# A change to a kernel

A Trainium2 kernel in raw Bass. Each change is traced through the code before it is run; then its result is given, and at the end why.

## The inputs

From the reference program:

~~~python
D_MODEL = 2048
BATCH = 1
SEQ = 256
DEPTH = 2
MIX_WIDTH = D_MODEL
MLSTM_WIDTH = MIX_WIDTH // 2
MLSTM_HEADS = 4
MLSTM_DV = MLSTM_WIDTH // MLSTM_HEADS
MLSTM_DK = MLSTM_DV // 2
MLSTM_CHUNK = 64
POOL_WIDTH = MIX_WIDTH - MLSTM_WIDTH
POOL_WINDOWS = (2, 4, 8, 16)
POOL_GROUP = POOL_WIDTH // len(POOL_WINDOWS)
EVEN_SIZES = (MLSTM_HEADS * MLSTM_DK, MLSTM_HEADS * MLSTM_DK, MLSTM_WIDTH, MLSTM_WIDTH, MLSTM_HEADS, MLSTM_HEADS, POOL_WIDTH)
EVEN_IN = sum(EVEN_SIZES)
GLA_HEADS = 4
GLA_DK_TOTAL = D_MODEL // 2
GLA_DV_TOTAL = D_MODEL
GLA_DK = GLA_DK_TOTAL // GLA_HEADS
GLA_DV = GLA_DV_TOTAL // GLA_HEADS
GLA_GATE_RANK = 16
GLA_TAU = 16.0
GLA_CHUNK = 32
ODD_SIZES = (GLA_DK_TOTAL, GLA_DK_TOTAL, GLA_DV_TOTAL, GLA_DV_TOTAL, GLA_GATE_RANK)
ODD_IN = sum(ODD_SIZES)
PEER_KEYS = 128
PEER_EXPERTS = PEER_KEYS * PEER_KEYS
PEER_HEADS = 8
PEER_QDIM = 256
PEER_HALF = PEER_QDIM // 2
PEER_TOPK = 16
PEER_BLOCK = 128
N_EVEN = (DEPTH + 1) // 2
N_ODD = DEPTH // 2
def setup_inputs(seed: int = 0) -> dict:
    key = jax.random.key(seed)
    ks = jax.random.split(key, 21)
    f32 = jnp.float32
    def nrm(k, shape, std):
        return jax.random.normal(k, shape, f32) * std
    def gain(k, shape):
        return 1.0 + 0.02 * jax.random.normal(k, shape, f32)
    return {
        'x': jax.random.normal(ks[0], (BATCH, SEQ, D_MODEL), f32),
        'e_norm': gain(ks[1], (N_EVEN, D_MODEL)),
        'e_w_in': nrm(ks[2], (N_EVEN, D_MODEL, EVEN_IN), D_MODEL ** -0.5),
        'e_b_igate': nrm(ks[3], (N_EVEN, MLSTM_HEADS), 0.1),
        'e_b_fgate': 3.0 + nrm(ks[4], (N_EVEN, MLSTM_HEADS), 0.5),
        'e_head_gain': gain(ks[5], (N_EVEN, MLSTM_WIDTH)),
        'e_w_pool': nrm(ks[6], (N_EVEN, len(POOL_WINDOWS), POOL_GROUP, POOL_GROUP), POOL_GROUP ** -0.5),
        'e_pool_scale': gain(ks[7], (N_EVEN, POOL_WIDTH)),
        'e_w_out': nrm(ks[8], (N_EVEN, MIX_WIDTH, D_MODEL), MIX_WIDTH ** -0.5),
        'o_norm': gain(ks[9], (N_ODD, D_MODEL)),
        'o_w_in': nrm(ks[10], (N_ODD, D_MODEL, ODD_IN), D_MODEL ** -0.5),
        'o_w_gate': nrm(ks[11], (N_ODD, GLA_GATE_RANK, GLA_DK_TOTAL), GLA_GATE_RANK ** -0.5),
        'o_b_gate': nrm(ks[12], (N_ODD, GLA_DK_TOTAL), 0.1),
        'o_head_gain': gain(ks[13], (N_ODD, GLA_DV_TOTAL)),
        'o_w_out': nrm(ks[14], (N_ODD, GLA_DV_TOTAL, D_MODEL), GLA_DV_TOTAL ** -0.5),
        'f_norm': gain(ks[15], (DEPTH, D_MODEL)),
        'f_w_q': nrm(ks[16], (DEPTH, D_MODEL, PEER_HEADS * PEER_QDIM), D_MODEL ** -0.5),
        'f_sub_keys': nrm(ks[17], (DEPTH, PEER_HEADS, 2, PEER_KEYS, PEER_HALF), PEER_HALF ** -0.5),
        'f_u': nrm(ks[18], (DEPTH, PEER_EXPERTS, D_MODEL), D_MODEL ** -0.5),
        'f_v': nrm(ks[19], (DEPTH, PEER_EXPERTS, D_MODEL), PEER_HEADS ** -0.5),
        'final_norm': gain(ks[20], (D_MODEL,)),
    }
def setup_inputs(seed=0):
    import zlib
    import numpy as np
    out = dict(_drawn_inputs(seed))
    spreads = {}
    factors = {'e_b_igate': 200.0, 'o_head_gain': 28.488, 'final_norm': 23.652}
    for name, (base, spread) in spreads.items():
        noise = np.random.default_rng([zlib.crc32(name.encode()), seed]).standard_normal(out[name].shape)
        drawn = base * np.exp(spread * noise) if base else spread * noise
        out[name] = jnp.asarray(drawn.astype(out[name].dtype))
    for name, factor in factors.items():
        out[name] = (out[name] * factor).astype(out[name].dtype)
    return out
~~~

## The kernel

This version passes the check below. Parts that the changes do not touch are left out, as marked.

~~~python
from contextlib import ExitStack
import concourse.bass as bass
import numpy as np
from concourse import mybir
F32 = mybir.dt.float32
F32R = mybir.dt.float32r
BF16 = mybir.dt.bfloat16
U32 = mybir.dt.uint32
ALU = mybir.AluOpType
ACT = mybir.ActivationFunctionType
AX = mybir.AxisListType
P = 128
D = 2048
T = 256
TB = T // P
KB = D // P
# ... lines 17 to 25 left out
N_KEYS = 128
HEADS = 8
TOPK = 16
ITEMS = TB * HEADS
DIRECT = N_KEYS // 2
SC_TOKENS = 16
SC_TURNS = T // SC_TOKENS
# ... lines 33 to 38 stand in the diff
RING = 4
HELD = 3
NEG = -1e30
PHASES = [("qk", 0, 16), ("v", 0, 16), ("p", 0, 16), ("o", 0, 16), ("out", 0, 32), ("wq", 0, 32),
          ("u", 0, 256), ("vt", 0, 256),
          ("qk", 1, 32), ("r", 1, 32), ("v", 1, 32), ("out", 1, 32), ("wq", 1, 32),
          ("u", 1, 256), ("vt", 1, 256)]
SLAB0, _n = {}, 0
for _name, _layer, _k in PHASES:
    SLAB0[_name, _layer] = _n
# ... lines 49 to 57 left out
XT, HT = 0, 4096
# ... lines 59 to 66 left out
F_GAIN, F_SCALED, F_OUT = 8192, 10240, 12288
K_QS, K_TK, K_SC, K_KEYS = 20480, 20992, 24576, 30720
def decoder_kernel(nc, x_in, dense0, dense1, u0, u1, v_tab, keys, gains, last_gain, gates_in, w_pool, inv_count,
                   w_glow, w_gate, out):
    ctx = ExitStack()
    with ctx:
        def sb(name, shape, dt=F32):
            return ctx.enter_context(nc.sbuf_tensor(name, shape, dt))
        def S(name):
            return ctx.enter_context(nc.semaphore(name))
        spill = nc.dram_tensor("x_spill", (P, TB * D), F32).ap()
        big = sb("big", [P, 32768])
        act_hi_t = sb("act_hi_t", [P, KB, T], F32R)
        act_lo_t = sb("act_lo_t", [P, KB, T], F32R)
# ... lines 81 to 91 left out
        epst = sb("epst", [P, 1])
# ... lines 93 to 107 left out
        small = sb("small", [P, 16])
# ... lines 109 to 111 left out
        ps = ctx.enter_context(nc.psum_tensor("ps", [P, 8, 512], F32))
        s_x = [S(f"s_x{c}") for c in range(4)]
        s_landed = [S(f"s_landed{s}") for s in range(RING)]
        s_gain = S("s_gain")
        s_consts = S("s_consts")
        s_spill = S("s_spill")
        s_reload = S("s_reload")
# ... lines 119 to 121 left out
        s_lo = S("s_lo")
        s_used = S("s_used")
# ... lines 124 to 126 left out
        s_xadd = S("s_xadd")
# ... lines 128 to 135 left out
        s_scaled = S("s_scaled")
        s_last_gain = S("s_last_gain")
# ... lines 138 to 179 left out
        s_sc = S("s_sc")
# ... lines 181 to 187 left out
        s_hot2 = S("s_hot2")
        s_hot_free = S("s_hot_free")
        s_ones = S("s_ones")
        s_gelu = S("s_gelu")
        s_mix = S("s_mix")
# ... lines 193 to 198 stand in the diff
            a = big[:, o:o + n]
            return a if k is None else a.rearrange("p (k t) -> p k t", k=k)
        def pool_bank(j):
            return ps[:, (5, 6, 7, 2)[j // 2], T * (j % 2):T * (j % 2) + T]
        SCORES_AT, OUTPUTS_AT = (0, 1, 3, 5), (2, 4, 6, 7)
# ... lines 204 to 207 left out
        GLA_AT = 1
# ... lines 209 to 236 left out
        def xs(tb, c):
            return at(XT + D * tb + 512 * c, 512)
        def rows_added(k, n):
            return 8 * (k - 1) + n
        CHUNKS = KB // 2
        FILL = {("h", 0): 0, ("y", 0): 1, ("k", 0): 2, ("h", 1): 3, ("y", 1): 4, ("k", 1): 5}
        block = ctx.enter_context(nc.Block())
        @block.sync
        def _(sp):
            for c in range(4):
                sp.dma_start(at(XT + 1024 * c, 1024), x_in[:, c // 2, 1024 * (c % 2):1024 * (c % 2 + 1)]).then_inc(s_x[c], 16)
            sp.dma_start(gain[:, :], gains).then_inc(s_gain, 16)
            def load(slot, n, src, wait=True):
                if wait:
                    sp.wait_ge(s_used, n - (RING - 1))
# ... lines 252 to 282 left out
        def _(pool):
# ... lines 284 to 324 left out
            pool.memset(credit[:, :], 0.0).then_inc(s_g, 4)
            pool.wait_ge(s_g, 4)
            pool.memset(credit[:, :], 0.0).then_inc(s_sc, 1)
            pool.wait_ge(s_sc, 1)
            pool.memset(credit[:, :], 0.0).then_inc(s_sc_ps, 1)
            def whole(fill):
                for c in range(CHUNKS):
                    pool.wait_ge(s_alo, KB * fill + 2 * c + 2)
                    pool.tensor_tensor(at(HT + 512 * c, 512, 2), act_hi_t[:, 2 * c:2 * c + 2, :].bitcast(F32),
                                       act_lo_t[:, 2 * c:2 * c + 2, :].bitcast(F32), ALU.add).then_inc(s_h, 1)
# ... lines 335 to 343 left out
            for g in range(4):
# ... lines 345 to 348 left out
                pool.tensor_tensor(pt, src, pt, ALU.subtract).then_inc(s_mixed, 1)
            def exponents():
# ... lines 351 to 354 left out
                pool.tensor_tensor(at(O_QE, 2048).rearrange("p (g t) -> p g t", t=G_SUB), b3,
                                   b3[:, :, mid:mid + 1].broadcast_to([P, 128, G_SUB]), ALU.subtract).then_inc(s_karg, 1)
                for g in range(T // G_SUB):
                    s0, n = g // G_PER * P, G_SUB * (g % G_PER + 1)
                    ref = G_SUB * g + mid
                    if g == 2:
                        for o, t in ((O_QX, P), (O_KX, 0)):
                            pool.tensor_tensor(at(o, 1024, 8), b8[:, :, t:t + P],
                                               b8[:, :, P - 1:P].broadcast_to([P, 8, P]), ALU.subtract).then_inc(s_karg, 1)
                    if g >= KE_BUFS:
                        pool.wait_ge(s_att_ps, att_count(g - KE_BUFS))
                    pool.tensor_tensor(ke_buf(g)[:, :, 0:n], b8[:, :, s0:s0 + n],
                                       b8[:, :, ref:ref + 1].broadcast_to([P, 8, n]), ALU.subtract).then_inc(s_karg, 1)
            for layer in range(2):
                if layer == 1:
                    whole(FILL["h", 1])
                    exponents()
                pool.wait_ge(s_xadd, rows_added(2 * layer + 1, 8))
                for c in range(PIECES):
                    pool.wait_ge(s_used, SLAB0["wq", layer] + 3 * c + 1)
                    pool.dma_start(spill[:, PIECE * c:PIECE * (c + 1)], at(XT + PIECE * c, PIECE)).then_inc(s_spill, 16)
# ... lines 376 to 387 stand in the diff
                    pool.dma_start(big[0:G_RANK, O_WGATE:O_WGATE + 1024], w_gate).then_inc(s_consts, 16)
                    pool.dma_start(at(K_KEYS, 2048), keys[1]).then_inc(s_keys, 16)
        @block.scalar
        def _(act):
            pending = [None]
# ... lines 393 to 397 left out
            def hi(slot, n):
                act.wait_ge(s_landed[slot], (n // RING + 1) * 16 if isinstance(n, int) else (n - slot) * 4 + 16)
                act.activation(w_hi[:, slot, :], w_raw[:, slot, :], ACT.Copy).then_inc(s_hi, 1)
# ... lines 401 to 410 left out
            def stream(name, layer, nblocks, evac, after=None):
# ... lines 412 to 428 left out
                def last():
# ... lines 430 to 434 left out
            def block_to(name, layer, o, func=ACT.Copy, width=T, skip=0, scale=1.0, hi_part=None):
                n0 = SLAB0[name, layer]
                turnwise = [0]
                def evac(b):
# ... lines 439 to 445 left out
                    act.wait_ge(s_used, b * 2 + (n0 + 2))
                    act.activation(dst, bank(par, T), func, scale=scale).then_inc(s_evac, 1)
                return evac
            def v_groups(layer, ngroups, o, row):
                n0 = SLAB0["v", layer]
                for g in range(ngroups):
# ... lines 452 to 459 left out
                    def evac(g=g):
                        act.wait_ge(s_used, n0 + 8 * g + 8)
                        for tb in range(TB):
                            act.activation(at(o + row * tb + 512 * g, 512), bank(3 + 2 * (g % 2) + tb),
                                           ACT.Copy).then_inc(s_vevac, 1)
                    pending[0] = evac
            def square(k, n):
                tb, c = ROWS[k][n]
                if k == 0:
                    act.wait_ge(s_x[2 * tb + c // 2], 16)
                else:
                    act.wait_ge(s_xadd, rows_added(k, n + 1))
                i = 4 * tb + c
                act.activation(at(HT + 512 * i, 512), xs(tb, c), ACT.Square,
                               accum_out=ssq[:, i:i + 1]).then_inc(s_square, 1)
            def deviation(k, tb):
                act.wait_ge(s_msum, TB * k + tb + 1)
                act.activation(root[:, tb:tb + 1], msum[:, tb:tb + 1], ACT.Sqrt, bias=epst[:, 0:1],
                               scale=1.0 / D).then_inc(s_root, 1)
            def deviations(k, n0=0):
                for n in range(n0, FIRST_DONE[k]):
                    square(k, n)
                deviation(k, 0)
# ... lines 483 to 490 stand in the diff
                                   scale=gain[:, G_NORM[k] + j:G_NORM[k] + j + 1]).then_inc(s_ahi, 1)
            def norm(k, n0):
                hi(0, n0)
                hi(1, n0 + 1)
                turned_hi(k)
                hi(2, n0 + 2)
                hi(3, n0 + 3)
            def out_squares(layer):
# ... lines 499 to 504 stand in the diff
                deviations(k, 6)
            def next_two(name, layer, b):
                n = SLAB0[name, layer] + 2 * b + 4
                hi(n % RING, n)
                hi((n + 1) % RING, n + 1)
            def chunk_hi(c):
# ... lines 511 to 519 stand in the diff
                act.wait_ge(s_grow, 1)
                chain(act.activation(rows(2), rows(1), ACT.Exp, scale=-1.0))
                act.activation(rows(2), rows(2), ACT.Ln, bias=1.0).then_inc(s_grow_act, 1)
                act.wait_ge(s_rows, 1)
                act.activation(rows(5), rows(1), ACT.Exp, scale=-1.0).then_inc(s_floor, 1)
# ... lines 525 to 545 left out
                beside = {b: (lambda h=h: exponentials(h)) for h, b in enumerate(SCORES_AT)}
# ... lines 547 to 552 left out
                beside = {0: squares, 1: roots, 4: lambda: pooled(range(4)), 5: lambda: pooled(range(4, 8))}
# ... lines 554 to 559 left out
                act.wait_ge(s_used, SLAB0["out", 0] - 1)
                for c in range(CHUNKS // 2):
                    chunk_hi(c)
                evac(7)
                for h in range(M_HEADS):
                    act.wait_ge(s_y, h + 1)
                    chunk_hi(CHUNKS // 2 + h)
# ... lines 567 to 573 stand in the diff
                    act.activation(big[0:G_RANK, O_GLT:O_GLT + T], ps[0:G_RANK, 7, 0:T], ACT.Copy).then_inc(s_gl, 1)
                def o_root(h):
                    act.wait_ge(s_ssq_ps, 2 + h + 1)
                    act.activation(at(O_B + T * h, T), o_sum(h), ACT.Sqrt, bias=epst[:, 0:1],
                                   scale=1.0 / G_DV).then_inc(s_hstd, 1)
# ... lines 579 to 596 left out
                beside = {1: gl_copy, 5: decay_exp, 6: decay_ln, 13: q_exp}
# ... lines 598 to 609 left out
                def v_evac(g):
                    act.wait_ge(s_used, SLAB0["v", 1] + 8 * g + 8)
                    for tb in range(TB):
                        act.activation(at(O_V + 2048 * tb + 512 * g, 512), bank(V_BANKS[g % 2][tb]),
                                       ACT.Copy).then_inc(s_vevac, 1)
                def o_evac(h):
                    act.wait_ge(s_o_ps, h + 1)
                    act.activation(at(O_KE + 1024 * h, 1024), banks(O_BANK, 2), ACT.Square).then_inc(s_osq, 1)
                    act.activation(at(HT + 1024 * h, 1024), banks(O_BANK, 2), ACT.Copy).then_inc(s_o, 1)
                act.wait_ge(s_evac, BLOCK0["out", 1])
                for g in range(G_HEADS):
                    for q in range(8):
                        if g and q == 0:
                            v_evac(g - 1)
                        if g == G_HEADS - 1 and q == 6:
                            act.wait_ge(s_used, SLAB0["out", 1] - 2)
# ... lines 626 to 644 left out
            def experts(layer):
                norm(2 * layer + 1, SLAB0["wq", layer])
                qbase = SLAB0["wq", layer]
# ... lines 648 to 676 left out
                ubase = SLAB0["u", layer]
                def ge(b, par, first=False):
                    act.wait_ge(s_used, b * 2 + (ubase + 2))
                    dst = at(b * T, T) if isinstance(b, int) else big[:, bass.ds(b * T, T)]
                    act.activation(dst, bank(par, T), ACT.Gelu).then_inc(s_evac, 1)
                act.wait_ge(s_spill, 16 * PIECES * (layer + 1))
# ... lines 683 to 697 left out
                def inside(b, par):
                    act.wait_ge(s_used, b * 2 + (ubase + 2))
                    act.activation(bank(par, T), bank(par, T), ACT.Gelu).then_inc(s_gelu, 1)
                def weighted(i, s):
                    act.wait_ge(s_key1, i * 8 + (8 * (SC_TURNS * layer - SC_FIRST) + s + 1))
# ... lines 703 to 708 left out
                def halves(n, k):
                    act.wait_ge(s_hot_free, n * 2 + (SC_TURNS * 8 * layer + 2))
                    act.wait_ge(s_g, n + (SC_TURNS * 4 * layer + 3))
                    low = ps[:, 4 + 2 * (k % 2):6 + 2 * (k % 2), :].rearrange("p b (x c e) -> p (b x) c e", x=2, c=WPARTS)
                    act.activation(whole_w[:, :, :], low[:, :, 1, :], ACT.Copy).then_inc(s_part, 1)
# ... lines 714 to 727 left out
                with act.Fori(SC_FIRST + 1, N_KEYS // 4) as i:
                    mix_turn(i)
                vbase = SLAB0["vt", layer]
                def c_hi(block_, buf):
                    src = at(block_ * T, T) if isinstance(block_, int) else big[:, bass.ds(block_ * T, T)]
                    act.activation(act_hi_t[:, buf, :], src, ACT.Copy).then_inc(s_chi, 1)
# ... lines 734 to 746 stand in the diff
                    for q in blocks:
                        hi(2 * q % 4, i * 2 * V_TURN + (vbase + 2 * q))
                        c_hi(i * V_TURN + q, q)
                        hi(2 * q % 4 + 1, i * 2 * V_TURN + (vbase + 2 * q + 1))
                v_blocks(0, range(2, V_TURN))
                act.wait_ge(s_mix, (N_KEYS - DIRECT) * (layer + 1))
                with act.Fori(1, N_KEYS // V_TURN - 1) as i:
                    v_blocks(i, range(V_TURN))
                i = N_KEYS // V_TURN - 1
                v_blocks(i, range(V_TURN - 4))
                for s in range(8):
# ... lines 758 to 768 stand in the diff
                act.activation(at(F_OUT + D + 512 * c, 512), at(F_SCALED + 512 * c, 512), ACT.Copy,
                               scale=rroot[:, 1:2]).then_inc(s_fin_act, 1)
        @block.vector
        def _(dve):
            count = [0]
# ... lines 774 to 777 left out
            def lo(slot, n):
                dve.wait_ge(s_hi, n + 1)
                dve.tensor_tensor(w_lo[:, slot, :], w_raw[:, slot, :], w_hi[:, slot, :].bitcast(F32),
                                  ALU.subtract).then_inc(s_lo, 1)
# ... lines 782 to 795 left out
            def residual(layer):
                n0 = SLAB0["out", layer]
                for s in range(RING, 32):
                    lo(s % RING, n0 + s)
                    if s % 8 == 3:
                        g = s // 8 - 1
                        dve.wait_ge(s_used, n0 + 8 * g + 8)
                        for tb in range(TB):
                            dve.tensor_tensor(xs(tb, g), xs(tb, g), bank(OUT_BANKS[layer][g % 2][tb]),
                                              ALU.add).then_inc(s_xadd, 1)
                k = 2 * layer + 1
                for tb in range(TB):
                    if tb == 0:
                        dve.wait_ge(s_ypart, 4 * layer + 1)
                    else:
                        dve.wait_ge(s_used, n0 + 32)
                    dve.tensor_tensor(xs(tb, 3), xs(tb, 3), bank(OUT_BANKS[layer][1][tb]), ALU.add).then_inc(s_xadd, 1)
                    deviation(k, tb)
            def deviation(k, tb):
                dve.wait_ge(s_square, 8 * k + (8 if tb else FIRST_DONE[k]))
                dve.tensor_reduce(msum[:, tb:tb + 1], ssq[:, 4 * tb:4 * tb + 4], AX.X, ALU.add).then_inc(s_msum, 1)
                dve.wait_ge(s_root, TB * k + tb + 1)
                ins = dve.reciprocal(rroot[:, tb:tb + 1], root[:, tb:tb + 1])
                if k == 4:
                    ins.then_inc(s_diag, 1)
# ... lines 821 to 828 stand in the diff
                                             scalar=gain[:, G_NORM[k] + j:G_NORM[k] + j + 1],
                                             in1=act_hi_t[:, j, :].bitcast(F32).rearrange("p (b t) -> p b t", b=TB),
                                             op0=ALU.mult, op1=ALU.subtract).then_inc(s_alo, 1)
            def next_two(name, layer, b):
                n = SLAB0[name, layer] + 2 * b + 4
                lo(n % RING, n)
                lo((n + 1) % RING, n + 1)
            def chunk_lo(fill, c):
                dve.wait_ge(s_ahi, KB * fill + 2 * c + 2)
                dve.tensor_tensor(act_lo_t[:, 2 * c:2 * c + 2, :], at(HT + 512 * c, 512, 2),
                                  act_hi_t[:, 2 * c:2 * c + 2, :].bitcast(F32), ALU.subtract).then_inc(s_alo, 2)
            def norm(k, fill, n0):
                lo(0, n0)
                lo(1, n0 + 1)
                turned_lo(k, fill)
# ... lines 844 to 854 stand in the diff
                dve.wait_ge(s_consts, 16 * N_CONSTS)
                dve.wait_ge(s_pool, POOL_CONSTS)
                dve.wait_ge(s_gates_ps, 1)
                chain(dve.tensor_scalar(rows(0), ps[0:4, 7, 0:T], gbias[0:4, 0:1], None, ALU.add))
                chain(dve.tensor_scalar(rows(3), ps[32:36, 7, 0:T], gbias[0:4, 1:2], None, ALU.add))
                dve.scalar_tensor_tensor(out=rows(1), in0=rows(3), scalar=-1.0, in1=rows(3), op0=ALU.mult,
# ... lines 861 to 869 left out
                dve.tensor_tensor(rows(1), rows(0), rows(3), ALU.add).then_inc(s_rows, 1)
                v_groups(0, 2)
                ahead(SLAB0["p", 0])
                def masked(h):
                    dve.wait_ge(s_d_ps, h + 1)
                    dve.tensor_tensor(at(E_PE + 384 * h, 384), bank(3 + h % 2, 384), at(E_MASK, 384),
                                      ALU.add).then_inc(s_dm, 1)
                def weights(h):
# ... lines 878 to 880 left out
                    dve.scalar_tensor_tensor(out=pe_h, in0=bank(5 + h % 2, 384), scalar=M_DK ** -0.5, in1=pe_h,
                                             op0=ALU.mult, op1=ALU.mult).then_inc(s_s, 1)
                def output(h):
# ... lines 884 to 889 left out
                    dve.tensor_tensor(at(HT + 2048 + 512 * h, 512, 2), bank(7, 512, 2),
                                      stdv[:, :].unsqueeze(1).broadcast_to([P, 2, T]), ALU.mult).then_inc(s_hn, 1)
# ... lines 892 to 894 left out
                def normalised(h):
# ... lines 896 to 898 left out
                    for j in (2 * h, 2 * h + 1):
                        tile = at(HT + 2048 + T * j, T)
                        ins = dve.scalar_tensor_tensor(out=tile, in0=tile, scalar=gain[:, G_EH + j:G_EH + j + 1],
                                                       in1=r, op0=ALU.mult, op1=ALU.mult)
                    chain(ins)
                def gated(h):
                    dve.wait_ge(s_evac, BLOCK0["o", 0] + 2 * h + 2)
                    y = at(HT + 2048 + 512 * h, 512)
                    dve.tensor_tensor(y, y, at(E_SO + 512 * h, 512), ALU.mult).then_inc(s_y, 1)
# ... lines 908 to 922 stand in the diff
                for c in range(CHUNKS // 2, CHUNKS):
                    chunk_lo(FILL["y", 0], c)
                next_two("o", 0, 7)
                residual(0)
            def odd():
# ... lines 928 to 935 left out
                def magnitude():
                    biased(1)
                    dve.wait_ge(s_bias, 2)
                    dve.scalar_tensor_tensor(out=at(O_KE + 2048, 2048), in0=at(O_KE, 2048), scalar=-1.0,
                                             in1=at(O_KE, 2048), op0=ALU.mult, op1=ALU.max).then_inc(s_la, 1)
# ... lines 941 to 950 left out
                def q_mul():
                    dve.wait_ge(s_evac, BLOCK0["qk", 1] + 8)
                    dve.wait_ge(s_kexp, 1)
                    dve.scalar_tensor_tensor(out=at(O_QE, 2048), in0=at(O_QE, 2048), scalar=G_DK ** -0.5,
                                             in1=at(O_Q, 2048), op0=ALU.mult, op1=ALU.mult).then_inc(s_ke, 1)
                def k_mul(g):
                    if g == 2:
                        dve.wait_ge(s_kexp, 4)
                        dve.scalar_tensor_tensor(out=at(O_QX, 1024, 8), in0=at(O_QX, 1024, 8), scalar=G_DK ** -0.5,
                                                 in1=at(O_Q, 2048, 8)[:, :, P:T], op0=ALU.mult,
                                                 op1=ALU.mult).then_inc(s_ke, 1)
                        dve.wait_ge(s_kexp, 5)
                        dve.tensor_tensor(at(O_KX, 1024, 8), at(O_KX, 1024, 8), at(O_K, 2048, 8)[:, :, 0:P],
                                          ALU.mult).then_inc(s_ke, 1)
# ... lines 965 to 968 left out
                    dve.tensor_tensor(ke, ke, at(O_K, 2048, 8)[:, :, s0:s0 + n], ALU.mult).then_inc(s_ke, 1)
                def causal():
                    dve.wait_ge(s_att_ps, T // G_SUB + 1)
                    for hp in range(2):
                        dve.tensor_tensor(at(O_ATT + 512 * hp, 512, 2), bank(3 + hp, 512, 2),
                                          tri01[:, :].unsqueeze(1).broadcast_to([P, 2, T]), ALU.mult).then_inc(s_att, 1)
                        dve.tensor_tensor(at(O_ATT + 1024 + 512 * hp, 512, 2)[:, :, P:T],
                                          bank(5 + hp, 512, 2)[:, :, P:T],
                                          tri01[:, 0:P].unsqueeze(1).broadcast_to([P, 2, P]), ALU.mult).then_inc(s_att, 1)
                beside = {2: [lambda: biased(0)], 3: [magnitude], 7: [decay, lambda: decay_sum(range(4))],
# ... lines 979 to 983 left out
                beside = {GLA_AT + i: [lambda i=i: k_mul(2 * i), lambda i=i: k_mul(2 * i + 1)] for i in range(8)}
# ... lines 985 to 1071 left out
            def experts(layer):
                norm(2 * layer + 1, FILL["k", layer], SLAB0["wq", layer])
                ubase = SLAB0["u", layer]
                def topk_turn(item, n0, slabs):
                    steps = list(topk_steps(item))
                    dve.sem_clear(s_tk)
                    tk_count[0] = 0
                    per = -(-len(steps) // len(slabs))
                    for s in slabs:
                        lo(s % 4, n0 + s)
                        for _ in range(per):
# ... lines 1083 to 1096 stand in the diff
                dve.tensor_tensor(cv[:, :, :], cv[:, :, :], csum[:, :].unsqueeze(2).broadcast_to([P, ITEMS, TOPK]),
                                  ALU.subtract).then_inc(s_cvs, 1)
                lo(0, ubase + 8 * (SC_FIRST - 1))
                lo(1, ubase + 8 * (SC_FIRST - 1) + 1)
                dve.wait_ge(s_cexp, layer + 1)
                chain(dve.tensor_reduce(csum[:, :], cv[:, :, :], AX.X, ALU.add))
                chain(dve.reciprocal(csum[:, :], csum[:, :]))
                dve.tensor_tensor(cv[:, :, :], cv[:, :, :], csum[:, :].unsqueeze(2).broadcast_to([P, ITEMS, TOPK]),
                                  ALU.mult).then_inc(s_slots, 1)
# ... lines 1106 to 1113 left out
                mixed0, spread0 = (N_KEYS - DIRECT) * layer, SC_TURNS * 4 * layer
                def gathered(n, k):
                    dve.wait_ge(s_part, n + spread0)
                    halves = ps[:, 4 + 2 * (k % 2):6 + 2 * (k % 2), :].rearrange("p b (x c e) -> p (b x) c e", x=2, c=WPARTS)
                    dve.tensor_tensor(whole_w[:, :, :], halves[:, :, 0, :], whole_w[:, :, :], ALU.add).then_inc(s_sum, 1)
                def spread(n, mixed):
                    if not (isinstance(mixed, int) and mixed == 0):
                        dve.wait_ge(s_mix, mixed + mixed0)
                    dve.wait_ge(s_sum, n + spread0)
# ... lines 1123 to 1125 left out
                    dve.tensor_tensor(dst, dst, whole_w[:, :, :].rearrange("p t e -> p e t"), ALU.mult).then_inc(s_g, 1)
# ... lines 1127 to 1134 left out
                def mix(n, par):
                    dve.wait_ge(s_g, n + (spread0 + 3))
                    dve.wait_ge(s_gelu, n + mixed0)
                    b = n + (DIRECT - 1)
                    dst = at(b * T, T) if isinstance(b, int) else big[:, bass.ds(b * T, T)]
                    dve.tensor_tensor(dst, dst, bank(par, T), ALU.mult).then_inc(s_mix, 1)
# ... lines 1141 to 1164 left out
                scatter_turn(SC_TURNS - 1)
                vbase = SLAB0["vt", layer]
                m0 = N_KEYS * layer
                def c_lo(block_, m, buf):
                    dve.wait_ge(s_chi, m + 1)
# ... lines 1170 to 1186 stand in the diff
                    for q in blocks:
                        lo(2 * q % 4, i * 2 * V_TURN + (vbase + 2 * q))
                        c_lo(i * V_TURN + q, i * V_TURN + (m0 + q), q)
                        lo(2 * q % 4 + 1, i * 2 * V_TURN + (vbase + 2 * q + 1))
                v_blocks(0, range(2, V_TURN))
# ... lines 1192 to 1202 stand in the diff
                    if c < 2:
                        dve.wait_ge(s_used, vbase + 2 * N_KEYS - RING)
                    elif n < 7:
                        dve.wait_ge(s_ypart, 4 * layer + 1 + (n - 4) + 1)
                    else:
# ... lines 1208 to 1223 stand in the diff
                                             scalar=rroot[:, tb:tb + 1], in1=at(F_GAIN + 512 * c, 512),
                                             op0=ALU.mult, op1=ALU.mult).then_inc(s_fin, 1)
                if layer == 1:
                    dve.wait_ge(s_diag, TB * k + 1)
                    finished(0, 0)
# ... lines 1229 to 1235 left out
                if layer == 1:
                    dve.wait_ge(s_diag, TB * k + 2)
# ... lines 1238 to 1244 left out
        def _(pe):
# ... lines 1246 to 1249 left out
            def half_block(slot, n, b, half, fill=None):
                pe.wait_ge(s_lo, n + 1)
                for k in range(8):
                    kb = 8 * half + k
                    if fill is not None:
                        pe.wait_ge(s_alo, KB * fill + max(kb, 3) + 1)
# ... lines 1256 to 1258 left out
                ins.then_inc(s_used, 1)
# ... lines 1260 to 1306 left out
            def out_gemm(layer, beside):
                n0 = SLAB0["out", layer]
                def piece(g, q, tb):
# ... lines 1310 to 1336 left out
            def even():
# ... lines 1338 to 1407 left out
                beside = {b: (lambda h=h: scores(h)) for h, b in enumerate(SCORES_AT)}
# ... lines 1409 to 1413 left out
            def odd():
# ... lines 1415 to 1453 left out
                beside = {1: low, 2: lambda: gate(0), 3: lambda: gate(1), 5: cleared}
# ... lines 1455 to 1490 left out
                v0 = SLAB0["v", 1]
# ... lines 1492 to 1512 left out
            def experts(layer):
# ... lines 1514 to 1534 left out
                def scatter_turn(i):
                    for b in range(4):
                        if isinstance(i, int) and b < 2:
                            pe.wait_ge(s_evac, ub + DIRECT + b - 1)
                        else:
                            pe.wait_ge(s_mix, i * 4 + ((N_KEYS - DIRECT) * layer + b - 1))
# ... lines 1541 to 1574 left out
                v0, m0 = SLAB0["vt", layer], N_KEYS * layer
                def v_piece(s, half, buf, tb, n, first=False):
                    t, c = slice(P * tb, P * (tb + 1)), slice(512 * n, 512 * (n + 1))
                    o = bank(4 * half + 2 * n + tb)
                    pe.matmul(o, act_lo_t[:, buf, t], w_hi[:, s % 4, c], start=first, stop=False, skip_group_check=True)
                    pe.matmul(o, act_hi_t[:, buf, t], w_lo[:, s % 4, c], start=False, stop=False, skip_group_check=True)
                    return pe.matmul(o, act_hi_t[:, buf, t], w_hi[:, s % 4, c], start=False, stop=False,
# ... lines 1582 to 1596 stand in the diff
                            ins.then_inc(s_used, 1)
                v_blocks(0, range(V_TURN))
                with pe.Fori(1, N_KEYS // V_TURN - 1) as i:
                    v_blocks(i, range(V_TURN))
                v_blocks(N_KEYS // V_TURN - 1, range(V_TURN - 4))
                for s in range(8 - HELD):
                    if s < 4:
                        pe.wait_ge(s_clo, m0 + N_KEYS - 4 + s + 1)
                    pe.wait_ge(s_lo, v0 + 2 * N_KEYS - 8 + s + 1)
                    for tb in range(TB):
# ... lines 1607 to 1622 stand in the diff
            experts(0)
            odd()
            experts(1)
INPUTS = ["x_in", "dense0", "dense1", "u0", "u1", "v_tab", "keys", "gains", "last_gain", "gates_in", "w_pool", "inv_count",
          "w_glow", "w_gate"]
# ... lines 1628 to 1676 left out
~~~

## The check

Each version is built for the chip and then run in the instruction-level simulator with its race detector on. The run must end, and the outputs must be finite and agree with the reference within bounds. A version can fail by a data race, a semaphore race, a deadlock, NaN or inf, wrong values, a read of memory that it has not written, or a refusal by the build. The simulator fills memory that was never written with NaN and refuses most reads of bytes that still belong to an earlier tile. The race detector takes semaphore waits and drains, with what follows from them, as order. Queue order serves between TensorE's matmuls and transposes, except in the row-tile case below; on another engine it does not order a compute instruction's write after an earlier compute instruction's read, whatever the distance. It also counts as data races, when nothing orders them, two engines on one PSUM bank and 32-partition quadrant, reads included; two matmuls from different row tiles of one tiling mode into one bank and quadrant; and two Pool instructions in which different Q7 cores both read or both write the same 16 partitions, the cores being counted from each operand's start partition. A wait on an engine's compute instruction covers its earlier compute instructions. Most reads of SBUF or PSUM bytes last written under another tensor's name are refused, padding included.

## Change 1, to the kernel above

~~~diff
--- before.py
+++ after.py
@@ -33,6 +33,10 @@
 WPARTS = 2
 PIECES = 8
 PIECE = KB * T // PIECES
+BACK = 16
+BACK_PIECE = KB * T // BACK
+GAIN_PIECES = 8
+GAIN_FROM = 5
 SC_FIRST = DIRECT // 4
 V_TURN = 8
 SLAB = 1024
@@ -193,6 +197,8 @@
         s_part = S("s_part")
         s_sum = S("s_sum")
         s_g = S("s_g")
+        s_chi_first = S("s_chi_first")
+        s_clo_first = S("s_clo_first")
         s_chi = S("s_chi")
         s_clo = S("s_clo")
         def at(o, n, k=None):
@@ -376,12 +382,16 @@
                 pool.wait_ge(s_spill, 16 * PIECES * (layer + 1))
                 pool.wait_ge(s_slots, layer + 1)
                 pool.memset(at(DIRECT * T, (N_KEYS - DIRECT) * T), 1.0).then_inc(s_ones, 1)
-                for c in range(PIECES):
-                    pool.wait_ge(s_used, SLAB0["vt", layer] + 2 * KB + RING + 4 * c)
-                    pool.dma_start(at(XT + PIECE * c, PIECE), spill[:, PIECE * c:PIECE * (c + 1)]).then_inc(s_reload, 16)
-                if layer == 1:
-                    pool.wait_ge(s_used, SLAB0["vt", 1] + N_KEYS + RING)
-                    pool.dma_start(at(F_GAIN, D), last_gain).then_inc(s_last_gain, 16)
+                for c in range(BACK):
+                    n = SLAB0["vt", layer] + 2 * KB + RING + 12 * c
+                    piece = slice(BACK_PIECE * c, BACK_PIECE * (c + 1))
+                    pool.wait_ge(s_used, n)
+                    pool.dma_start(at(XT + BACK_PIECE * c, BACK_PIECE), spill[:, piece]).then_inc(s_reload, 16)
+                    g = c - GAIN_FROM
+                    if layer == 1 and 0 <= g < GAIN_PIECES:
+                        w = D // GAIN_PIECES
+                        pool.wait_ge(s_used, n + 6)
+                        pool.dma_start(at(F_GAIN + w * g, w), last_gain[:, w * g:w * (g + 1)]).then_inc(s_last_gain, 16)
                 if layer == 0:
                     pool.wait_ge(s_used, SLAB0["qk", 1])
                     pool.dma_start(at(O_WGL, 256), w_glow).then_inc(s_consts, 16)
@@ -483,8 +493,10 @@
                 for n in range(FIRST_DONE[k], 8):
                     square(k, n)
                 deviation(k, 1)
-            def turned_hi(k):
-                for j in range(KB):
+            def root_table():
+                act.activation(small[:, 14:15], epst[:, 0:1], ACT.Sqrt)
+            def turned_hi(k, js=range(KB)):
+                for j in js:
                     if j % 4 == 0:
                         act.wait_ge(s_turned, TB * KB * k + KB + j + 4)
                     act.activation(act_hi_t[:, j, :].rearrange("p (b t) -> p b t", b=TB), turned(j), ACT.Copy,
@@ -499,6 +511,8 @@
                 n0, k = SLAB0["out", layer], 2 * layer + 1
                 for s in range(RING, 32):
                     hi(s % RING, n0 + s)
+                    if s == 8 and layer == 0:
+                        root_table()
                     if s % 8 == 3:
                         square(k, s // 8 * 2 - 2)
                         square(k, s // 8 * 2 - 1)
@@ -511,9 +525,15 @@
                 act.activation(act_hi_t[:, 2 * c:2 * c + 2, :], at(HT + 512 * c, 512, 2), ACT.Copy).then_inc(s_ahi, 2)
             def even():
                 act.wait_ge(s_pool, IDENT_CONSTS)
+                root_table()
                 deviations(0)
                 act.wait_ge(s_gain, 16)
-                norm(0, 0)
+                hi(0, 0)
+                turned_hi(0, range(8))
+                hi(1, 1)
+                turned_hi(0, range(8, KB))
+                hi(2, 2)
+                hi(3, 3)
                 stream("qk", 0, 8, block_to("qk", 0, E_Q))
                 ahead(SLAB0["v", 0])
                 rows = lambda r: big[0:4, E_ROWS + T * r:E_ROWS + T * (r + 1)]
@@ -567,7 +587,7 @@
                 next_two("o", 0, 7)
                 out_squares(0)
             def odd():
-                deviations(2)
+                deviations(2, 4)
                 norm(2, SLAB0["qk", 1])
                 def gl_copy():
                     act.wait_ge(s_gl_ps, 1)
@@ -734,13 +754,16 @@
                 last = SC_TURNS * 4
                 hi(0, vbase)
                 halves(last - 1, 2)
+                act.wait_ge(s_g, SC_TURNS * 2 * (2 * layer + 1) + 4)
+                act.wait_ge(s_used, vbase - 1)
+                act.activation(act_hi_t[:, 0, 0:P], at(0, P), ACT.Copy).then_inc(s_chi_first, 1)
+                halves(last, 3)
                 hi(1, vbase + 1)
-                halves(last, 3)
+                inside(N_KEYS - 1, 1)
                 act.wait_ge(s_g, SC_TURNS * 4 * (layer + 1) + 4)
-                act.wait_ge(s_used, vbase - 1)
-                c_hi(0, 0)
+                act.activation(act_hi_t[:, 0, P:T], at(P, P), ACT.Copy).then_inc(s_chi, 1)
                 c_hi(1, 1)
-                inside(N_KEYS - 1, 1)
+                root_table()
                 hi(2, vbase + 2)
                 hi(3, vbase + 3)
                 def v_blocks(i, blocks):
@@ -758,11 +781,14 @@
                     hi(s % 4, vbase + 2 * N_KEYS - 8 + s)
                     if s < 4:
                         c_hi(N_KEYS - 4 + s, V_TURN - 4 + s)
+                    if s >= 6:
+                        square(2 * layer + 2, 2 * s - 12)
+                        square(2 * layer + 2, 2 * s - 11)
             even()
             experts(0)
             odd()
             experts(1)
-            deviations(4)
+            deviations(4, 4)
             act.wait_ge(s_diag, TB * 4 + 2)
             act.wait_ge(s_scaled, 2)
             for c in range(2):
@@ -821,8 +847,8 @@
                 else:
                     chain(ins)
                     dve.tensor_scalar(diag[:, tb, :], ident[:, :], rroot[:, tb:tb + 1], None, ALU.mult).then_inc(s_diag, 1)
-            def turned_lo(k, fill):
-                for j in range(KB):
+            def turned_lo(k, fill, js=range(KB)):
+                for j in js:
                     if j % 4 == 0:
                         dve.wait_ge(s_ahi, KB * fill + j + 4)
                     dve.scalar_tensor_tensor(out=act_lo_t[:, j, :].rearrange("p (b t) -> p b t", b=TB), in0=turned(j),
@@ -844,11 +870,16 @@
                 lo(2, n0 + 2)
                 lo(3, n0 + 3)
             def even():
-                dve.wait_ge(s_gain, 16)
                 dve.wait_ge(s_pool, IDENT_CONSTS)
                 for tb in range(TB):
                     deviation(0, tb)
-                norm(0, FILL["h", 0], 0)
+                dve.wait_ge(s_gain, 16)
+                lo(0, 0)
+                turned_lo(0, FILL["h", 0], range(8))
+                lo(1, 1)
+                turned_lo(0, FILL["h", 0], range(8, KB))
+                lo(2, 2)
+                lo(3, 3)
                 stream("qk", 0, 16)
                 ahead(SLAB0["v", 0])
                 rows = lambda r: big[0:4, E_ROWS + T * r:E_ROWS + T * (r + 1)]
@@ -908,15 +939,21 @@
                 beside = {b: (lambda h=h: head_scores(h)) for h, b in enumerate(SCORES_AT)}
                 beside.update({b: (lambda h=h: output(h)) for h, b in enumerate(OUTPUTS_AT)})
                 for b in range(8):
-                    next_two("p", 0, b)
-                    beside[b]()
+                    if b == 6:
+                        n = SLAB0["p", 0] + 2 * b + 4
+                        lo(n % RING, n)
+                        beside[b]()
+                        lo((n + 1) % RING, n + 1)
+                    else:
+                        next_two("p", 0, b)
+                        beside[b]()
                 beside = {b: (lambda h=b - 2: normalised(h)) for b in range(2, 6)}
                 for b in range(7):
                     next_two("o", 0, b)
                     if b in beside:
                         beside[b]()
-                for h in range(3):
-                    gated(h)
+                    if b >= 4:
+                        gated(b - 4)
                 for c in range(CHUNKS // 2):
                     chunk_lo(FILL["y", 0], c)
                 gated(3)
@@ -1083,14 +1120,16 @@
                             if steps:
                                 steps.pop(0)()
                 qbase = SLAB0["wq", layer]
-                with dve.Fori(1, 6) as i:
+                with dve.Fori(1, 4) as i:
                     for s in range(RING):
                         lo(s, i * RING + (qbase + s))
-                dve.wait_ge(s_sc, 16 * layer + 3)
-                topk_turn(0, qbase + 24, range(8))
+                for item in range(2):
+                    dve.wait_ge(s_sc, 16 * layer + 2 * item + 3)
+                    topk_turn(item, qbase + 16 + 8 * item, range(8))
                 ahead(ubase)
                 dve.wait_ge(s_sc, 16 * (layer + 1) + 1)
-                topk_turn(1, ubase, range(4, 8))
+                for s in range(RING):
+                    lo(s, ubase + RING + s)
                 with dve.Fori(1, ITEMS - 1) as i:
                     topk_turn(i + 1, i * 8 + ubase, range(8))
                 chain(dve.tensor_copy(csum[:, :], cv[:, :, 0:1].rearrange("p i k -> p (i k)")))
@@ -1170,17 +1209,22 @@
                     src = at(block_ * T, T) if isinstance(block_, int) else big[:, bass.ds(block_ * T, T)]
                     dve.tensor_tensor(act_lo_t[:, buf, :], src, act_hi_t[:, buf, :].bitcast(F32),
                                       ALU.subtract).then_inc(s_clo, 1)
+                def first_lo(t):
+                    return dve.tensor_tensor(act_lo_t[:, 0, t], big[:, t], act_hi_t[:, 0, t].bitcast(F32), ALU.subtract)
                 last = SC_TURNS * 4
                 mix(last - 1, 0)
                 lo(0, vbase)
                 gathered(last - 1, 2)
                 spread(last - 1, last - 1)
-                lo(1, vbase + 1)
+                dve.wait_ge(s_chi_first, layer + 1)
+                first_lo(slice(0, P)).then_inc(s_clo_first, 1)
                 gathered(last, 3)
                 spread(last, last - 1)
-                c_lo(0, m0, 0)
+                lo(1, vbase + 1)
+                mix(last, 1)
+                dve.wait_ge(s_chi, m0 + 1)
+                first_lo(slice(P, T)).then_inc(s_clo, 1)
                 c_lo(1, m0 + 1, 1)
-                mix(last, 1)
                 lo(2, vbase + 2)
                 lo(3, vbase + 3)
                 def v_blocks(i, blocks):
@@ -1192,11 +1236,6 @@
                 with dve.Fori(1, N_KEYS // V_TURN - 1) as i:
                     v_blocks(i, range(V_TURN))
                 v_blocks(N_KEYS // V_TURN - 1, range(V_TURN - 4))
-                for s in range(8):
-                    lo(s % 4, vbase + 2 * N_KEYS - 8 + s)
-                    if s < 4:
-                        c_lo(N_KEYS - 4 + s, m0 + N_KEYS - 4 + s, V_TURN - 4 + s)
-                dve.wait_ge(s_reload, 16 * PIECES * (layer + 1))
                 k = 2 * layer + 2
                 def add(n):
                     tb, c = BY_BANK[n]
@@ -1208,16 +1247,26 @@
                         dve.wait_ge(s_used, vbase + 2 * N_KEYS)
                     dve.tensor_tensor(xs(tb, c), xs(tb, c), bank(2 * c + tb),
                                       ALU.add).then_inc(s_xadd, 1)
-                for n in range(4):
+                def scaled(c):
+                    dve.tensor_tensor(at(F_SCALED + 512 * c, 512), xs(1, c), at(F_GAIN + 512 * c, 512),
+                                      ALU.mult).then_inc(s_scaled, 1)
+                for s in range(8):
+                    lo(s % 4, vbase + 2 * N_KEYS - 8 + s)
+                    if s < 4:
+                        c_lo(N_KEYS - 4 + s, m0 + N_KEYS - 4 + s, V_TURN - 4 + s)
+                    if s == 5:
+                        dve.wait_ge(s_reload, 16 * BACK * (layer + 1))
+                    if s in (5, 6):
+                        add(2 * s - 10)
+                        add(2 * s - 9)
+                if layer == 1:
+                    dve.wait_ge(s_last_gain, 16 * GAIN_PIECES)
+                    dve.wait_ge(s_xadd, rows_added(k, 4))
+                    scaled(0)
+                for n in range(4, 6):
                     add(n)
                 if layer == 1:
-                    dve.wait_ge(s_last_gain, 16)
-                    dve.wait_ge(s_xadd, rows_added(k, 4))
-                    for c in range(2):
-                        dve.tensor_tensor(at(F_SCALED + 512 * c, 512), xs(1, c), at(F_GAIN + 512 * c, 512),
-                                          ALU.mult).then_inc(s_scaled, 1)
-                for n in range(4, 6):
-                    add(n)
+                    scaled(1)
                 deviation(k, 0)
                 def finished(tb, c):
                     dve.scalar_tensor_tensor(out=at(F_OUT + D * tb + 512 * c, 512), in0=xs(tb, c),
@@ -1582,15 +1631,21 @@
                                      skip_group_check=True)
                 def v_blocks(i, blocks):
                     for q in blocks:
-                        pe.wait_ge(s_clo, i * V_TURN + (m0 + q + 1))
                         first = isinstance(i, int) and i == 0 and q == 0
+                        if not first:
+                            pe.wait_ge(s_clo, i * V_TURN + (m0 + q + 1))
                         for half in range(2):
                             s = 2 * q + half
                             pe.wait_ge(s_lo, i * 2 * V_TURN + (v0 + s + 1))
                             if first and half:
                                 pe.wait_ge(s_g, SC_TURNS * 4 * (layer + 1) + 4)
-                            for n in (1, 0):
-                                for tb in range(TB):
+                            for tb in range(TB):
+                                if first and not half:
+                                    if tb == 0:
+                                        pe.wait_ge(s_clo_first, layer + 1)
+                                    else:
+                                        pe.wait_ge(s_clo, m0 + 1)
+                                for n in (1, 0):
                                     if first and not half and n == 0:
                                         pe.wait_ge(s_mix, (N_KEYS - DIRECT) * (layer + 1) - 1 + tb)
                                     ins = v_piece(s, half, q, tb, n, first)
@@ -1607,16 +1662,14 @@
                         for n in range(2):
                             ins = v_piece(s, s // 4, V_TURN - 4 + s % 4, tb, n)
                     ins.then_inc(s_used, 1)
-                for tb in range(TB):
-                    for n in range(2):
-                        for s in range(8 - HELD, 8):
-                            if tb == 0 and n == 0:
-                                pe.wait_ge(s_lo, v0 + 2 * N_KEYS - 8 + s + 1)
-                            ins = v_piece(s, 1, V_TURN - 4 + s % 4, tb, n)
-                            if tb == 1 and n == 1:
-                                ins.then_inc(s_used, 1)
-                        if tb == 0 or n == 0:
+                for s in range(8 - HELD, 8):
+                    pe.wait_ge(s_lo, v0 + 2 * N_KEYS - 8 + s + 1)
+                    for tb, n in ((0, 0), (0, 1), (1, 0)):
+                        ins = v_piece(s, 1, V_TURN - 4 + s % 4, tb, n)
+                        if s == 7:
                             ins.then_inc(s_ypart, 1)
+                for s in range(8 - HELD, 8):
+                    v_piece(s, 1, V_TURN - 4 + s % 4, 1, 1).then_inc(s_used, 1)
                 if layer == 0:
                     turn(2)
             even()
~~~

### Trace

1. The diff, in order.
- Constants: `BACK=16`, `BACK_PIECE=256`, `GAIN_PIECES=8`, `GAIN_FROM=5`. New semaphores are `s_chi_first` and `s_clo_first`.
- Pool: the reload of x goes in 16 pieces, and the final gain in 8 pieces of 256 columns.
- Scalar: `root_table()` writes `small[:,14:15]`. `turned_hi` takes a range. `even` interleaves hi with turned. The end of `experts` takes block 0 in two token halves and moves `inside(N_KEYS - 1, 1)`. Squares 0..3 move into the last slabs, and `deviations(2,4)` and `deviations(4,4)` skip them.
- Vector: `turned_lo` takes a range, and the gain wait moves. `p` block 6 and `gated` are reordered. Top-k item 1 moves into `wq`. `first_lo` is new and `mix(last, 1)` moves. The first four `add` calls come earlier, and `scaled(1)` comes later, behind `add(4)` and `add(5)`.
- TensorE: the first v block runs tb-outer. The held slabs run s-outer with `s_ypart` at s=7.

2. Reload. Piece c waits for `vt+36+12c`: 36, 48, ..., 216. At 36, slabs 0..35 are used, so blocks 0..17 have been split and consumed; the target is blocks 0..15. Gain pieces wait for 102 up to 186, and F_GAIN is blocks 32..39; block 39 is finished at 80. DVE waits for `16 * BACK * (layer + 1)` = 256 or 512, the full total, and for 128 on `s_last_gain`. The Trainium skill warns that, when DMAs in flight share one semaphore, a count short of the total can be filled by another DMA. This closes.

3. `root_table`. It reads `epst` after `IDENT_CONSTS`. The memset of `epst` and the other uses of `small` are in omitted lines. Column 14 is inside 16. Its calls are far apart, with waits on later scalar work in between. Nothing printed contradicts it.

4. Start of `even`. Scalar goes hi(0), turned 0..7, hi(1), turned 8..15. DVE goes lo(0), turned_lo 0..7 (waits `s_ahi` 4, 8), lo(1) (waits `s_hi` 2), then the rest. Each wait is for something scalar issues earlier in the same order. Gain is first read in `turned_lo`, after the moved `dve.wait_ge(s_gain, 16)`. There is no cycle.

5. `gated(b - 4)` for b=4,5,6 gives h=0,1,2. `normalised` runs at b=2..5 for h=0..3, so each comes first. `gated(h)` waits for o-block 2h+2, at most 6 for h=2, and the slabs lo'd by b=6 reach block 8. This closes. Top-k: `Fori(1,4)` covers slabs 4..15, items 0 and 1 cover 16..31, with score waits of 3 and 5 above the base. The scoring producers are omitted; the number of `lo` calls agrees, 32.

6. Tail of v. PE runs s=0..4, so `s_used` reaches 253. DVE at s=5 runs `add(0)`, waiting for 252, which PE meets with lo 0..4. Scalar at s=6 issues hi(6) and then squares 0 and 1, needing adds 0 and 1 from DVE's s=5. DVE's lo(6) needs hi(6), already issued. There is no cycle. Banks: half 0 is 0..3 and held slabs write 4..7, so DVE reads separate banks. `s_ypart` still rises in the order bank 4, 6, 5, and bank 7 follows with three `s_used` increments. Squares 0..3 plus 4..7 total 8, so `s_square` agrees.

7. Scaled. `scaled(1)` reads `xs(1,1)`, covered by `rows_added(k, 4)`. F_SCALED blocks 40..43 were read long before, and DVE has since waited on `s_used`. This closes.

8. Early half of block 0. `s_g` starts at 4 and rises 64 per layer. Scalar waits for `32*(2*layer+1)+4`, which is 32 spreads, or 8 turns of 16 tokens, 128 tokens. `halves(last-1)` has already waited for 62 spreads. `act_hi_t[:,0,...]` is written after `s_used` vbase-1, when only the last slab remains, reading k 8..15. Could this wait stall PE? Slab vbase-2 needs `s_mix` up to 62 of the layer, and DVE gives 63 first. No printed dependence on `halves(last)` leads to it.

9. First v block on PE. For tb=0 it waits for `s_clo_first`, then bank 2, then bank 0 with `s_mix` 63. For tb=1 it waits for `s_clo` m0+1, then bank 3, and bank 1 after `s_mix` 64. Banks 0 and 1 are the parity banks read by mixes 63 and 64. This agrees.

10. The moved `mix(last, 1)`. The new DVE order is `gathered(last, 3)`, `spread(last, last - 1)`, `lo(1, vbase + 1)`, `mix(last, 1)`, and only then the wait on `s_chi`. Is mix(64) ordered after spread(64)?
- spread(64) does `dst = dst * whole_w` over a view with all experts for its 4 tokens. 1024 PSUM values are 4 tokens x 2 parts x 128 experts. The definition of dst is omitted, but the overlap shows in spread waiting on `s_mix` and mix waiting on `s_g`, and blocks 64..127 are preset to ones to receive the weights.
- mix(64) has b = 64+63 = 127 and reads and writes all 256 tokens of block 127, the last four among them.

11. The waits of mix(64), layer 0. `dve.wait_ge(s_g, n + (spread0 + 3))` is 67. spread(64) takes `s_g` from 67 to 68, so 67 covers spread(63) only. `s_gelu` 64 comes from `inside(127)`, which scalar now issues before its wait for 68; before it lie `halves(64)` (waits `s_g` 67) and `hi(1, vbase+1)`. `inside` itself waits for `s_used` vbase, from a u slab. `lo(1)` waits for `s_hi`, signalled from that same place. None of these follows spread(64).

12. In the old order `c_lo(0, m0, 0)` stood between them: it waited for `s_chi` m0+1, which scalar raised after `s_g` 68. That chain ordered spread(64) before mix(64). It now comes after mix. The Trainium skill's VectorE page says DRAIN does not make a same-engine read-after-write safe and calls for a semaphore. `lo(1)` in between may hide it in values, but it is not an order for the detector.

13. Weighing. No deadlock or unwritten read shows in the printed lines. The fault met first is the unordered pair spread(64), mix(64) on tokens 252..255 of block 127, on any schedule, already in layer 0. Values would probably come out right, so the forecast is a data race report. The remaining doubt is the omitted dst of spread.

Verdict before the run: it fails with a data race (chance of passing: 12 in 100).

### Result

The version failed with a data race.

~~~text
RaceCondition: Single-core race (core 0)
READ(big) without proper synchronization with prior op WRITE(big) which is DVE instruction #1356, but this READ is only synchronized with DVE instructions through #1355.
Prior Instruction I-4541 : DVE TensorTensor wait:S[s_sum]>=64 out=[dt.float32@big_set+252:[[32768, 128], [256, 128], [1, 4]]] in=[dt.float32@big_set+252:[[32768, 128], [256, 128], [1, 4]], dt.float32@whole_w_53_set:[[512, 128], [1, 128], [128, 4]]] op=AluOpType.mult  update:S[s_g]++1
Current Instruction I-4546 : DVE TensorTensor wait:S[s_gelu]>=64 out=[dt.float32@big_set+32512:[[32768, 128], [1, 256]]] in=[dt.float32@big_set+32512:[[32768, 128], [1, 256]], dt.float32@ps_set+512:[[4096, 128], [1, 256]]] op=AluOpType.mult  update:S[s_mix]++1
~~~

## Trying a fix

Steps 10 to 12 found it: I-4541, updating `s_g`, is `spread(last, last - 1)`; I-4546, reading block 127 at 32512, is `mix(last, 1)`. Its `s_g` wait of 67 stops short of that spread's 68. The repair waits for that count, leaving `mix` in its new place.

~~~diff
--- before.py
+++ after.py
@@ -1222,4 +1222,5 @@
                 spread(last, last - 1)
                 lo(1, vbase + 1)
+                dve.wait_ge(s_g, SC_TURNS * 4 * (layer + 1) + 4)
                 mix(last, 1)
                 dve.wait_ge(s_chi, m0 + 1)
~~~

The wait needs 68 in layer 0 and 132 in layer 1, exactly what the spread just issued raises, so it orders `mix(last, 1)` without waiting on anything later. No deadlock is added. The first fault stopped the run before the new tail with `first_lo`, the split reload, early adds and squares, and all of layer 1; those rest partly on left-out lines. Their printed waits agree, so a pass is likely. Chance of passing: 85 in 100.

The patched version passed the check.

The run confirms that the added wait closes the reported pair and that the tail and layer 1 pass behind it; the patched version was not run on a chip. The patch cures the fault: 68, and 132 in layer 1, is the count that the last spread raises. It gives up only the chance that `mix(last, 1)` starts before that spread completes; the new order of the change stays. The printed lines show no other place to mend. One sentence before the run needs a correction: the first call, `first_lo(slice(0, P))`, stands before `spread(last, last - 1)` in DVE's order, so it had run before the first fault, and only the second call, `first_lo(slice(P, T))`, had not been reached in layer 0.

## Why change 1 failed

The rule comes from the check: a wait or drain orders accesses, and queue order outside TensorE does not order one compute instruction's access after another's. Before the change both the `s_chi` wait in `c_lo(0, m0, 0)` and the `s_gelu` count from `inside` followed scalar's wait for the last spread. On a chip the VectorE page asks for a semaphore, but measured that one intervening DVE op removes the stale read, and `lo(1, vbase + 1)` intervenes; harm is unclear.

The trace in hindsight. The forecast of a data race was right. Steps 10 to 12 decided it and hold. Step 12 credits the old `s_chi` chain and leaves out that the old `s_gelu` count also followed the wait for 68, which is an omission.

Step 10 inferred the omitted `dst`; the message confirms it. Step 3 rested on left-out uses of `small`, and the tail in steps 6 and 7 on the left-out `BY_BANK`. The patched version keeps both, and the reload, tail and half-block changes, so the check accepts them together; the chip is not settled by that.

To carry over. When an instruction outside TensorE is moved ahead of another wait, or an instruction whose count it waits for is moved earlier, recount whether its remaining waits still reach the last write to the elements it reads, and the last accesses to those it writes; here 67 stopped one spread short of 68.
